# A change to a kernel

A Trainium2 kernel in raw Bass for eight cores. Each change is traced through the code before it is run; then its result is given, and at the end why.

## The inputs

From the reference program:

~~~python
D_MODEL = 1024
BATCH = 16
SEQ = 2048
DEPTH = 2
N_META = 16
BLOCK = 128
PAD_FRONT = BLOCK - N_META
ATT_HEADS = 8
ATT_KV_HEADS = 2
ATT_HEAD_DIM = 64
ATT_WIDTH = ATT_HEADS * ATT_HEAD_DIM
ATT_KV_WIDTH = ATT_KV_HEADS * ATT_HEAD_DIM
WINDOW = 128
N_BUCKETS = 32
MAX_EXACT = N_BUCKETS // 2
MAX_DISTANCE = 128
RET_HEADS = 4
RET_HEAD_DIM = 128
RET_WIDTH = RET_HEADS * RET_HEAD_DIM
ROT_BASE = 10000.0
CONV_WIDTH = 512
CONV_K = 3
N_BRANCH = 3
BRANCH_WIDTH = 512
SPLITS = (ATT_WIDTH, ATT_KV_WIDTH, ATT_KV_WIDTH, ATT_WIDTH,
          RET_WIDTH, RET_WIDTH, RET_WIDTH, RET_WIDTH,
          CONV_WIDTH, CONV_WIDTH, CONV_WIDTH, CONV_WIDTH,
          N_BRANCH * D_MODEL)
PROJ_WIDTH = 8448
RMS_EPS = 1e-6
GN_EPS = 1e-6
NEG_INF = -1e30
kernel_name = "hybrid_gated_swa_retention_shortconv"
def setup_inputs(seed: int = 0) -> dict:
    key = jax.random.key(seed)
    ks = jax.random.split(key, 10)
    f32 = jnp.float32
    x = jax.random.normal(ks[0], (BATCH, SEQ, D_MODEL), f32)
    meta_tokens = jax.random.normal(ks[1], (N_META, D_MODEL), f32)
    rel_bias = 0.1 * jax.random.normal(ks[2], (N_BUCKETS, ATT_HEADS), f32)
    norm_pre = 1.0 + 0.01 * jax.random.normal(ks[3], (DEPTH, D_MODEL), f32)
    w_in = jax.random.normal(ks[4], (DEPTH, D_MODEL, PROJ_WIDTH), f32) * (D_MODEL ** -0.5)
    conv_w = jax.random.normal(ks[5], (DEPTH, CONV_K, CONV_WIDTH), f32) * (CONV_K ** -0.5)
    attn_sinks = 0.5 * jax.random.normal(ks[6], (DEPTH, ATT_HEADS), f32)
    w_branch = jax.random.normal(ks[7], (DEPTH, N_BRANCH, BRANCH_WIDTH, D_MODEL), f32) * (BRANCH_WIDTH ** -0.5)
    w_out = jax.random.normal(ks[8], (DEPTH, D_MODEL, D_MODEL), f32) * (D_MODEL ** -0.5)
    norm_post = 1.0 + 0.01 * jax.random.normal(ks[9], (DEPTH, D_MODEL), f32)
    return {"x": x, "meta_tokens": meta_tokens, "rel_bias": rel_bias, "norm_pre": norm_pre,
            "w_in": w_in, "conv_w": conv_w, "attn_sinks": attn_sinks, "w_branch": w_branch,
            "w_out": w_out, "norm_post": norm_post}
~~~

## The kernel

This version passes the check below. Parts that the changes do not touch are left out, as marked.

~~~python
import math
from contextlib import ExitStack
import numpy as np
import concourse.bass as bass
import concourse.mybir as mybir
from concourse.bass_utils import run_bass_kernel_spmd
F32 = mybir.dt.float32
BF16 = mybir.dt.bfloat16
I32 = mybir.dt.int32
ALU = mybir.AluOpType
AF = mybir.ActivationFunctionType
AX = mybir.AxisListType
D = 1024
PW = 8448
NM = 16
NEG = -1.0e30
# ... lines 17 to 23 left out
class Buf:
    __slots__ = ("name", "writers", "readers")
    def __init__(self, name=""):
        self.name = name
        self.writers = {}
        self.readers = {}
# ... lines 30 to 34 left out
class Op:
    __slots__ = ("eng", "fn", "waits", "signal", "dma", "order", "sigval", "end")
# ... lines 37 to 44 left out
class Rec:
# ... lines 46 to 49 left out
    def transpose(self, *a, **k):
        self.calls.append(lambda e: e.transpose(*a, **k))
# ... lines 52 to 55 left out
    def tensor_copy(self, *a, **k):
        self.calls.append(lambda e: e.tensor_copy(*a, **k))
    def tensor_tensor(self, *a, **k):
        self.calls.append(lambda e: e.tensor_tensor(*a, **k))
    def tensor_scalar(self, *a, **k):
        self.calls.append(lambda e: e.tensor_scalar(*a, **k))
# ... lines 62 to 71 left out
    def memset(self, *a, **k):
        self.calls.append(lambda e: e.memset(*a, **k))
    def reciprocal(self, *a, **k):
        self.calls.append(lambda e: e.reciprocal(*a, **k))
    def dma_start(self, *a, **k):
        self.calls.append(lambda e: e.dma_start(*a, **k))
    def wait_ge(self, *a, **k):
        self.calls.append(lambda e: e.wait_ge(*a, **k))
# ... lines 80 to 83 left out
class Sched:
# ... lines 85 to 95 left out
    def add(self, eng, fn, reads=(), writes=(), dma=None, end=0.0):
        rec = Rec()
        fn(rec)
        op = Op()
        op.eng = eng
        op.fn = rec.play
        op.waits = []
        op.signal = False
        op.dma = dma
        op.sigval = None
        op.end = end
        if dma is not None:
            dma.count += 16
            op.order = dma.count
        else:
            self.ncomp[eng] += 1
            op.order = self.ncomp[eng]
        seen = self.seen[eng]
        best = {}
        for d in self.deps(reads, writes):
            if d.dma is None and d.eng == "pe" and eng == "pe" and dma is None:
                continue
            if d.dma is not None and d.dma.group and d.dma is dma:
                continue
            key = id(d.dma) if d.dma is not None else d.eng
            order = (1 << 60) if (d.dma is not None and d.dma.group) else d.order
            if seen.get(key, -1) >= order:
                continue
            seen[key] = order
            best[key] = d
        for d in best.values():
            op.waits.append(d)
            d.signal = True
        mykey = id(dma) if dma is not None else eng
        for b in writes:
            if b.readers:
                b.writers = {mykey: op}
                b.readers = {}
            else:
                b.writers[mykey] = op
        for b in reads:
            b.readers[mykey] = op
        self.q[eng].append(op)
        return op
    def emit(self, block, sems):
# ... lines 141 to 148 left out
        for eng in ENGS:
            ops = self.q[eng]
            def body(e, ops=ops, eng=eng):
                for op in ops:
                    for d in op.waits:
                        if d.dma is not None:
                            e.wait_ge(d.dma.sem, d.dma.count if d.dma.group else d.order)
# ... lines 156 to 158 left out
                    if op.dma is not None:
                        ins.then_inc(op.dma.sem, 16)
# ... lines 161 to 163 left out
class Tok:
    __slots__ = ("n", "wait")
    def __init__(self, n=1):
        self.n = n
        self.wait = []
class Pool:
    def __init__(self, items, name):
        self.free = list(items)
        self.name = name
        self.wait = []
        for it in self.free:
            it.pool = self
class Alloc:
    __slots__ = ("pool",)
    def __init__(self, pool):
        self.pool = pool
class Req:
    __slots__ = ("alts", "reads", "writes", "pools", "dma", "slack", "nbytes")
    def __init__(self, alts, reads=(), writes=(), pools=(), dma=None, slack=None, nbytes=0):
        self.alts = alts
        self.reads = list(reads)
        self.writes = list(writes)
        self.pools = pools
        self.dma = dma
        self.slack = slack
        self.nbytes = nbytes
# ... lines 190 to 201 left out
class Weaver:
    def __init__(self, S):
        self.S = S
# ... lines 205 to 211 left out
    def spawn(self, gen, prio, name=""):
        self.n += 1
        f = Flow(gen, prio, self.n, name)
        self.open[self.n] = name
        self.step(f, None)
    def hit(self, tok):
        tok.n -= 1
        if tok.n == 0:
            w, tok.wait = tok.wait, []
            for f in w:
                self.step(f, None)
    def put(self, *items):
        for it in items:
            p = it.pool
            if p.wait:
                f = p.wait.pop(0)
                self.step(f, it)
            else:
                p.free.append(it)
    def step(self, f, val):
        while True:
# ... lines 233 to 238 left out
            if isinstance(r, Tok):
                if r.n <= 0:
                    continue
                r.wait.append(f)
                return
            if isinstance(r, Alloc):
# ... lines 245 to 248 left out
                r.pool.wait.append(f)
# ... lines 250 to 262 left out
        return sorted(pool.free, key=self.avail)[k]
    def est(self, r):
# ... lines 265 to 269 left out
        for p, k in need.items():
            if len(p.free) < k:
                return None
            tp = max(tp, sorted(self.avail(i) for i in p.free)[k - 1] + LAT)
        ds = list(self.S.deps(r.reads, r.writes))
        for a in r.alts:
# ... lines 276 to 280 left out
            for d in ds:
                x = d.end + (lat if (d.eng != eng or d.dma is not None) else (0.0 if eng == "pe" else 0.06))
# ... lines 283 to 287 left out
    def run(self):
        while self.live:
# ... lines 290 to 299 left out
            _, f, (t0, a) = pick
# ... lines 301 to 304 left out
            for p in r.pools:
                it = self.pick(p)
                p.free.remove(it)
                got.append(it)
            eng, fn, dur = a
            if r.dma is not None:
# ... lines 311 to 313 left out
                self.bus = start + r.nbytes / rate
# ... lines 315 to 320 left out
                    self.gaps[f.name] = self.gaps.get(f.name, 0.0) + t0 - self.t["pe"]
                self.t[eng] = end
                self.busy[eng] += dur
            w = r.writes + [it.b for it in got]
            self.S.add(eng, (lambda e, fn=fn, got=got: fn(e, *got)) if got else fn, r.reads, w, r.dma, end)
            self.step(f, got)
# ... lines 327 to 341 stand in the diff
    nf = np.maximum(n, 1).astype(np.float32)
    large = 16 + (np.log(nf / np.float32(16)) / np.float32(math.log(128 / 16)) * np.float32(16)).astype(np.int32)
    large = np.minimum(large, 31)
    return np.where(n < 16, n, large)
def bucket_runs():
    bk = t5_bucket_np(np.arange(128))
    runs = []
    d = 16
    while d < 128:
        e = d
        while e + 1 < 128 and bk[e + 1] == bk[d]:
            e += 1
        runs.append((int(bk[d]), d, e))
        d = e + 1
    return runs
def host_consts(npos):
    half = 64
    lin = np.linspace(0.0, 1.0, half, dtype=np.float32)
    theta = (np.float32(1.0) / np.power(np.float32(10000.0), lin)).astype(np.float32)
    pos = np.arange(npos).astype(np.float32)
    ang = (pos[None, :] * theta[:, None]).astype(np.float32)
    cos = np.cos(ang).astype(np.float32)
    sin = np.sin(ang).astype(np.float32)
    rot = np.stack([np.concatenate([cos, cos], 0), np.concatenate([sin, -sin], 0)], axis=1)
    lg = np.array(LG)
    i = np.arange(128, dtype=np.float64)
    cf = np.zeros((128, 528), np.float32)
    jj = np.arange(128)[:, None]
    ii = np.arange(128)[None, :]
    for h in range(4):
        cf[:, h * 128:(h + 1) * 128] = (ii >= jj) / G128[h]
        cf[:, 512 + h] = np.exp(-i * lg[h]) * (128.0 ** -0.5)
        cf[:, 516 + h] = GN_EPS * np.exp(-2.0 * i * lg[h]) / (G128[h] ** 2)
    ident = np.eye(128, dtype=np.float32)
    return np.ascontiguousarray(rot, dtype=np.float32), cf, ident
W_TILES = [
# ... lines 378 to 382 left out
for _d in range(8):
    W_TILES.append(("m%d" % _d, [(5376 + g * 1024 + _d * 128, 5376 + g * 1024 + (_d + 1) * 128) for g in G_ORDER]))
def tile_plan():
    plan = {}
    off = 0
    for nm, rs in W_TILES:
        n = sum(b - a for a, b in rs)
        plan[nm] = (8, n, off)
        off += 8 * 128 * n
    for q in range(4):
        plan["b%d" % q] = (12, 256, off)
        off += 12 * 128 * 256
    for h in range(2):
        plan["o%d" % h] = (8, 512, off)
        off += 8 * 128 * 512
    return plan, off
def pack_weights(w_in, w_branch, w_out):
    depth = w_in.shape[0]
    plan, total = tile_plan()
    out = np.empty((depth, total), np.float32)
    for l in range(depth):
        for nm, rs in W_TILES:
            kc, n, off = plan[nm]
            t = np.concatenate([w_in[l][:, a:b] for a, b in rs], axis=1)
            out[l, off:off + 1024 * n] = t.reshape(8, 128, n).transpose(1, 0, 2).ravel()
        for q in range(4):
            kc, n, off = plan["b%d" % q]
            t = w_branch[l][:, :, q * 256:(q + 1) * 256].reshape(12, 128, n)
            out[l, off:off + 12 * 128 * n] = t.transpose(1, 0, 2).ravel()
        for h in range(2):
            kc, n, off = plan["o%d" % h]
# ... lines 414 to 419 stand in the diff
    nc = bass.Bass("TRN2", target_bir_lowering=False)
    S = Sched()
    W = Weaver(S)
    SL = nblk * 128
    nck = nblk // NB
    CW = NB * 128
    plan, total = tile_plan()
    def din(name, shape):
        return nc.dram_tensor(name, list(shape), F32, kind="ExternalInput").ap()
    x_d = din("x", [nseq, SL, D])
    meta_d = din("meta_tokens", [NM, D])
# ... lines 431 to 437 stand in the diff
    cf_d = din("c_f32", [128, 528])
    id_d = din("c_ident", [128, 128])
    out_d = nc.dram_tensor("out", [nseq, SL, D], F32, kind="ExternalOutput").ap()
    wb_h = nc.dram_tensor("w_bf16", [depth, total], BF16)
    xs_d = nc.dram_tensor("xs", [max(depth - 1, 1), nseq, SL, D], F32).ap()
    xm_d = nc.dram_tensor("xm", [max(depth - 1, 1), NM, D], F32).ap()
    G_h = nc.dram_tensor("Gscr", [8, 128, 384], F32)
    es = ExitStack()
    with es:
        cnt = [0]
        def sb(shape, dt, name):
            cnt[0] += 1
            nm = "%s_%d" % (name, cnt[0])
            return TB(es.enter_context(nc.sbuf_tensor(nm, list(shape), dt)), Buf(nm))
        def sem(name):
            cnt[0] += 1
            return es.enter_context(nc.semaphore("%s_%d" % (name, cnt[0])))
        def dsem(name, group=False):
            return DmaSem(sem(name), group)
        def pool(n, shape, dt, name, nsem=0):
            items = [sb(shape, dt, name) for _ in range(n)]
            for it in items:
                it.sems = [dsem("d_" + name) for _ in range(nsem)]
# ... lines 461 to 463 left out
        for k in range(8):
            ps_items.append(TB(es.enter_context(nc.psum_tensor("ps%d" % k, [128, 512], F32)), Buf("ps%d" % k)))
        PS = Pool(ps_items, "psum")
        cf = sb([128, 528], F32, "cf")
        ident = sb([128, 128], BF16, "ident")
        maskT = cf.t[:, 0:512]
        gk_tok = cf.t[:, 512:516]
        epsT = cf.t[:, 516:520]
        bias = sb([128, 8, 256], BF16, "bias")
        sink = sb([128, depth * 8], F32, "sink")
        nsink = sb([128, depth * 8], F32, "nsink")
        wcv = sb([128, depth, 3, 4], F32, "wcv")
        gpre = sb([128, D], F32, "gpre")
        gpost = sb([128, D], F32, "gpost")
        gsem = [dsem("d_g") for _ in range(2)]
        rot = sb([128, 2, CW], F32, "rot")
        rot_sem = dsem("d_rot")
        rotm = sb([128, 2, NM], F32, "rotm")
# ... lines 482 to 484 left out
        hTm_p = pool(1, [128, 8, NM], BF16, "hTm")
        c4 = pool(8, [128, 4, CW], BF16, "c4")
        c4m = pool(9, [128, 4, NM], BF16, "c4m")
        Vm = sb([NM, 1, 512], BF16, "Vm")
        kT = sb([128, 2, 128 + CW], BF16, "kT")
        kTm = sb([128, 2, NM], BF16, "kTm")
        Vx = sb([128, NB + 1, 2, 65], BF16, "Vx")
        Vxm = sb([NM, 1, 2, 65], BF16, "Vxm")
        u = sb([128, 4, 2 + CW], BF16, "u")
        um = sb([128, 4, 2 + NM], BF16, "um")
        p_p = pool(2, [128, 4, 256], BF16, "p")
# ... lines 496 to 503 left out
        tm_p = pool(8, [128, CW], BF16, "tm")
        y_p = pool(3, [128, 512], BF16, "y")
        is_p = pool(2, [128, 512], BF16, "isT")
        kt_p = pool(2, [128, 512], BF16, "ktok")
        cc_p = pool(2, [128, CW], BF16, "cc")
        f_p = pool(12, [128, 512], F32, "f")
# ... lines 510 to 556 stand in the diff
            m.l, m.s, m.k, m.meta, m.W, m.nb, m.T = l, None, -1, True, NM, 1, NM
            m.full = l < depth - 1
            cs = []
            for s in range(nseq):
                for k in range(nck):
                    c = Chunk()
                    c.l, c.s, c.k, c.meta, c.W, c.nb, c.T = l, s, k, False, CW, NB, 128
                    c.full = True
                    cs.append(c)
            layers.append((m, cs))
        groups = []
        chunks = []
        for m, cs in layers:
            groups.append([m, cs[0]])
            groups.extend([c] for c in cs[1:])
            chunks.extend([m] + cs)
        for i, c in enumerate(chunks):
            c.i = i
            c.hT_ok = Tok(c.nb)
            c.q_ok = Tok(4)
            c.kv_ok = Tok(5 if not c.meta else 4)
            c.ag_ok = Tok(4)
            c.rk_ok = Tok(4)
            c.rq_ok = Tok(4)
            c.rv_ok = Tok(c.nb)
            c.rg_ok = Tok(4)
            c.br_ok = [Tok(c.nb), Tok(c.nb), Tok(4)]
            c.S_done = Tok(2 * c.nb)
            c.att_n = 2 * c.nb
            c.PV_done = Tok(2 * c.nb)
            c.u_done = Tok(4)
            c.ret_n = 2 * c.nb - 1 if c.meta else 2 * c.nb
            c.Yb = [None] * (c.nb + 1)
            c.Yb_ok = [Tok() for _ in range(c.nb + 1)]
            c.Y_done = Tok()
            c.tm = {}
            c.tm_ok = {(d, g): Tok() for d in range(8) for g in range(3)}
            c.mx_ok = Tok(8)
            c.x_ok = [Tok() for _ in range(c.nb)]
            c.stored = [Buf("xs_%d_%d" % (i, b)) for b in range(c.nb)]
            c.rot_ok = Tok()
            c.rot_n = 8
            c.rot_done = Tok(8)
# ... lines 600 to 602 left out
        gp_ok = [Tok() for _ in range(depth)]
        gp_free = [Tok(sum(c.nb for c in chunks if c.full and c.l == l)) for l in range(depth)]
# ... lines 605 to 613 left out
        def dve(fn, n, reads, writes=(), pools=(), dur=None):
            return Req([("dve", fn, t_dps(n) if dur is None else dur)], reads, writes, pools)
        def act(fn, n, reads, writes=(), pools=(), ptr=0):
            return Req([("act", fn, t_act(n, ptr))], reads, writes, pools)
        def either(fa, fd, n, reads, writes=(), pools=(), nd=None):
            return Req([("act", fa, t_act(n)), ("dve", fd, t_dps(n if nd is None else nd))], reads, writes, pools)
        def copy_alts(out, in_, n, reads, writes, pools=()):
            return either(lambda e: e.copy(out=out, in_=in_), lambda e: e.tensor_copy(out=out, in_=in_), n, reads, writes, pools)
        def rsqrt(dst, src, tmp, rw):
            n = dst.shape[1]
            a, b, c = (tmp.t[0:dst.shape[0], k * n:(k + 1) * n] for k in range(3))
            ai = tmp.t.bitcast(I32)[0:dst.shape[0], 0:n]
# ... lines 626 to 628 left out
                      n, bufs, [tmp.b], dur=q)
            yield dve(lambda e: e.tensor_scalar(out=dst.bitcast(I32), in0=ai, scalar1=-1.0, scalar2=1597463007.0,
                                                op0=ALU.mult, op1=ALU.add), n, bufs, bufs, dur=q)
            for _ in range(2):
                yield dve(lambda e: e.tensor_tensor(out=a, in0=dst, in1=dst, op=ALU.mult), n, bufs, bufs, dur=q)
                yield dve(lambda e: e.tensor_tensor(out=b, in0=a, in1=src, op=ALU.mult), n, bufs, bufs, dur=q)
                yield dve(lambda e: e.tensor_scalar(out=c, in0=b, scalar1=-0.5, scalar2=1.5, op0=ALU.mult, op1=ALU.add),
# ... lines 636 to 649 stand in the diff
                    dst = slot.t[:, 0:sz]
                    if first:
                        src = bass.AP(wp_h, l * total + off, [[sz, 128], [1, sz]])
                        yield Req([("pool", lambda e: e.dma_start(out=dst, in_=src), 0.0)], [], [slot.b], dma=slot.sems[0],
                                  nbytes=sz * 256)
                        bb = wb_b.setdefault((l, nm), Buf("wb"))
                        bsrc = bass.AP(wb_h, l * total + off, [[sz, 128], [1, sz]])
                        box = w_tok(gi, nm)
                        box[1] = slot
                        yield Req([("sp", lambda e: e.dma_start(out=bsrc, in_=dst), 0.0)], [slot.b], [bb], dma=slot.sems[2],
                                  nbytes=sz * 256)
                        W.hit(box[0])
                    else:
                        bsrc = bass.AP(wb_h, l * total + off, [[sz, 128], [1, sz]])
                        yield Req([("sp", lambda e: e.dma_start(out=dst, in_=bsrc), 0.0)], [wb_b[(l, nm)]], [slot.b],
                                  dma=slot.sems[1], nbytes=sz * 256)
# ... lines 666 to 671 stand in the diff
            kc, n, off = plan[nm]
            slot = box[1]
            return slot, slot.t[:, 0:kc * n].rearrange("p (a b) -> p a b", a=kc)
        def load_x(c, b, it, s_):
            r = c.T
            if c.l == 0:
                src = meta_d if c.meta else x_d[c.s, (c.k * NB + b) * 128:(c.k * NB + b + 1) * 128, :]
# ... lines 679 to 683 left out
            return Req([("sp", lambda e: e.dma_start(out=it.t[0:r, :], in_=src), 0.0)], rd, [it.b], dma=s_, nbytes=r * 4096)
        def norm_flow():
            lay = -1
            for c in chunks:
                if c.l != lay:
                    lay = c.l
                    yield Req([("sp", lambda e, l=lay: e.dma_start(out=gpre.t[:], in_=npre_d[l:l + 1, :].broadcast_to([128, D])), 0.0)],
                              [], [gpre.b], dma=gsem[0], nbytes=1 << 19)
                    yield dve(lambda e: e.tensor_scalar(out=gpre.t[:], in0=gpre.t[:], scalar1=32.0, scalar2=None, op0=ALU.mult),
                              1024, [gpre.b], [gpre.b])
                c.hT = yield Alloc(hTm_p if c.meta else hT_p)
                r = c.T
                for b0 in range(0, c.nb, 2):
# ... lines 697 to 699 left out
                    for b in bs:
                        if c.l > 0:
                            yield by_key[(c.l - 1, c.s, c.k)].x_ok[b]
                        it = yield Alloc(x_p)
                        yield load_x(c, b, it, it.sems[0])
                        xs.append(it)
                    st = yield Alloc(sm_p)
                    tmp = yield Alloc(sm_p)
                    hs = []
                    for j in range(nbb):
                        hh = yield Alloc(h_p)
                        hs.append(hh)
# ... lines 712 to 714 left out
                    yield dve(lambda e: e.tensor_scalar(out=st.t[0:r, 2:2 + nbb], in0=st.t[0:r, 0:nbb], scalar1=1024.0 * RMS_EPS,
                                                        scalar2=None, op0=ALU.add), 2, [st.b], [st.b], dur=0.16)
                    yield from rsqrt(st.t[0:r, 4:4 + nbb], st.t[0:r, 2:2 + nbb], tmp, [st.b])
                    for j in range(nbb):
                        hh = hs[j]
                        yield dve(lambda e, j=j, hh=hh: e.scalar_tensor_tensor(
                            out=hh.t[0:r, :], in0=xs[j].t[0:r, :], scalar=st.t[0:r, 4 + j:5 + j], in1=gpre.t[0:r, :],
                            op0=ALU.mult, op1=ALU.mult), 1100, [xs[j].b, st.b, gpre.b], [hh.b])
                        W.put(xs[j])
                        W.spawn(norm_out(c, bs[j], hh), 2, "norm_out")
# ... lines 725 to 888 left out
        def load_rot(c):
# ... lines 890 to 896 left out
            yield Req([("sp", lambda e: e.dma_start(out=rot.t[:], in_=rot_d[:, :, p0:p0 + CW]), 0.0)], [], [rot.b], dma=rot_sem,
                      nbytes=1 << 19)
            W.hit(c.rot_ok)
        def proj_flow():
            for gi, grp in enumerate(groups):
# ... lines 902 to 950 left out
                for c in grp:
                    c.V = Vm if c.meta else (yield Alloc(c4))
                    for b in range(c.nb):
                        (ps,) = yield Req([("pe", lambda e, ps, c=c, b=b: proj_tok(c, slot, wv, b, 0, 512, 0, ps)(e), t_mm(8, 512))],
                                          [slot.b, c.hT.b], pools=(PS,), slack=0.15)
                        W.spawn(ev_rv(c, b, ps), 1, "ev_rv")
                    W.spawn(ret_state(c), 0, "ret_state")
                    if c.full:
                        W.spawn(ret_out(c), 0, "ret_out")
                W.put(slot)
                for nm in ("ag", "rg"):
                    slot, wv = yield from w_take(gi, nm)
                    for c in grp:
                        if not c.full:
                            continue
                        dst = yield Alloc(c4m if c.meta else c4)
                        if nm == "ag":
# ... lines 968 to 970 left out
                        for ct in range(4):
                            (ps,) = yield proj(c, slot, wv, ct * 128)
                            W.spawn(ev_gate(c, ct, ps, dst, c.ag_ok if nm == "ag" else c.rg_ok), 1, "ev_gate")
                    W.put(slot)
                for c in grp:
                    W.spawn(halo(c), 1, "halo")
                wcc, vcc = yield from w_take(gi, "cc")
                wcx, vcx = yield from w_take(gi, "cx")
                for c in grp:
                    for ct in range(4):
                        (ps,) = yield proj(c, wcc, vcc, ct * 128)
                        W.spawn(ev_cc(c, ct, ps), 1, "ev_cc")
                        (ps,) = yield proj(c, wcx, vcx, ct * 128)
                        W.spawn(ev_cx(c, ct, ps), 1, "ev_cx")
                W.put(wcc, wcx)
                slot, wv = yield from w_take(gi, "cg")
                for c in grp:
                    if not c.full:
                        continue
                    c.cga = yield Alloc(c4m if c.meta else c4)
                    for ct in range(4):
                        (ps,) = yield proj(c, slot, wv, ct * 128)
                        W.spawn(ev_gate(c, ct, ps, c.cga, c.cg_ok), 1, "ev_gate")
                W.put(slot)
                slot, wv = yield from w_take(gi, "cb")
                for c in grp:
                    if not c.full:
                        continue
                    for ct in range(4):
                        (ps,) = yield proj(c, slot, wv, ct * 128)
                        W.spawn(ev_cb(c, ct, ps), 1, "ev_cb")
                W.put(slot)
                for d in range(8):
                    slot, wv = yield from w_take(gi, "m%d" % d)
                    for c in grp:
                        if not c.full:
                            continue
                        for i, g in enumerate(G_ORDER):
                            (ps,) = yield proj(c, slot, wv, i * 128)
                            W.spawn(ev_tm(c, d, g, ps), 1, "ev_tm")
                    W.put(slot)
                for c in grp:
                    W.put(c.hT)
# ... lines 1014 to 1024 stand in the diff
                for k in range(4):
                    ins = e.transpose(out=v[:, k * r:(k + 1) * r], in_=ya.t[0:r, k * 128:(k + 1) * 128], identity=ident.t[0:r, 0:r])
# ... lines 1027 to 1033 stand in the diff
            W.put(ps)
            W.hit(c.br_ok[0])
        def attn_half(c, b, g, ya, done):
            r = c.T
            first = (not c.meta) and c.k == 0 and b == 0
            if c.meta:
                kv, k0, nk, kbs = kTm, 0, NM, [(0, NM, Vxm, 0)]
                b0 = 128
            elif first:
                kv, k0, nk, kbs = kT, 128 - NM, 128 + NM, [(0, NM, Vx, 0), (NM, 128, Vx, 1)]
                b0 = 128 - NM
# ... lines 1045 to 1050 stand in the diff
                    for hh in range(2):
                        p0 = hh * 64
                        sl = g if hh == 0 else 1 - g
                        ins = e.matmul(sc[hh].t[0:r, cc * 256:cc * 256 + nk],
                                       lhsT=c.qT.t[p0:p0 + 64, 2 * g + cc, b * 128:b * 128 + r],
                                       rhs=kv.t[p0:p0 + 64, sl, k0:k0 + nk], start=True, stop=True)
                return ins
            s0, s1 = yield Req([("pe", fn, t_mm(2, 256) + 0.1)], [c.qT.b, kv.b], pools=(PS, PS))
            sc = (s0, s1)
            W.hit(c.S_done)
# ... lines 1061 to 1068 stand in the diff
                    out=ss.t[0:r, :, 0:nk], in0=sc[hh].t[0:r, :].rearrange("p (a b) -> p a b", a=2)[:, :, 0:nk],
                    in1=bias.t[0:r, 4 * g + hh:4 * g + hh + 3:2, b0:b0 + nk], op=ALU.add), 2 * nk, [sc[hh].b, bias.b], pools=(ssb_p,))
                W.put(sc[hh])
                ss2.append(ss)
            for hh in range(2):
                yield dve(lambda e: e.tensor_reduce(out=st.t[0:r, 2 * hh:2 * hh + 2], in_=ss2[hh].t[0:r, :, 0:nk], axis=AX.X, op=ALU.max),
                          2 * nk, [ss2[hh].b], [st.b], dur=t_dsb(2 * nk))
            yield dve(lambda e: e.scalar_tensor_tensor(
                out=st.t[0:r, 20:24].rearrange("p (a b) -> p b a", a=2), in0=st.t[0:r, 0:4].rearrange("p (b a) -> p b a", b=2),
                scalar=-1.0, in1=nsink.t[0:r, c.l * 8 + 4 * g:c.l * 8 + 4 * g + 4].rearrange("p (a b) -> p b a", a=2),
                op0=ALU.mult, op1=ALU.min), 4, [st.b, nsink.b], [st.b], dur=0.18)
            for j in range(4):
                hh, cc = j % 2, j // 2
                yield act(lambda e: e.activation(out=p.t[0:r, j, 0:nk], in_=ss2[hh].t[0:r, cc, 0:nk], func=AF.Exp, scale=1.0,
                                                 bias=st.t[0:r, 20 + j:21 + j]), nk, [ss2[hh].b, st.b], [p.b], ptr=1)
            W.put(*ss2)
            yield dve(lambda e: e.tensor_tensor(out=st.t[0:r, 4:8], in0=st.t[0:r, 20:24],
                                                in1=sink.t[0:r, c.l * 8 + 4 * g:c.l * 8 + 4 * g + 4], op=ALU.add),
                      4, [st.b, sink.b], [st.b], dur=0.16)
            yield act(lambda e: e.activation(out=st.t[0:r, 8:12], in_=st.t[0:r, 4:8], func=AF.Exp), 4, [st.b], [st.b])
            def fnt(e, ps):
                v = ps.t.bitcast(BF16)
                for j in range(4):
                    for i, (o, n, _, _) in enumerate(kbs):
# ... lines 1093 to 1095 left out
            (ps,) = yield Req([("pe", fnt, t_mm(8, 128))], [p.b, ident.b], pools=(PS,))
            W.put(p)
            pT = yield Alloc(pT_p)
            if c.meta or first:
                for i, (o, n, _, _) in enumerate(kbs):
# ... lines 1101 to 1112 left out
            (ps,) = yield Req([("pe", fnv, t_mm(8, 65))], [pT.b, (Vxm if c.meta else Vx).b], pools=(PS,))
# ... lines 1114 to 1116 left out
            yield dve(lambda e: e.tensor_tensor(out=st.t[0:r, 12:16].unsqueeze(2), in0=ov[:, :, 64:65],
                                                in1=st.t[0:r, 8:12].unsqueeze(2), op=ALU.add), 4, [ps.b, st.b], [st.b], dur=0.2)
            yield dve(lambda e: e.reciprocal(out=st.t[0:r, 16:20], in_=st.t[0:r, 12:16]), 4, [st.b], [st.b], dur=0.2)
            yield dve(lambda e: e.tensor_tensor(out=ya.t[0:r, g * 256:(g + 1) * 256].rearrange("p (g c) -> p g c", g=4),
                                                in0=ov[:, :, 0:64],
                                                in1=st.t[0:r, 16:20].unsqueeze(2).broadcast_to([r, 4, 64]), op=ALU.mult),
# ... lines 1123 to 1184 left out
        def ret_out(c):
# ... lines 1186 to 1198 left out
            yield dve(lambda e: e.tensor_tensor(
                out=mv.t[0:r, 0:n].rearrange("p (a b) -> p a b", b=4), in0=var.rearrange("p (a b) c -> p a (b c)", b=4),
                in1=epsT[0:r].unsqueeze(1).broadcast_to([r, c.nb, 4]), op=ALU.add), n, [st.b, cf.b], [mv.b], dur=0.18)
            tmp = yield Alloc(sm_p)
            yield from rsqrt(mv.t[0:r, 16:16 + n], mv.t[0:r, 0:n], tmp, [mv.b])
            W.put(tmp)
            left = Tok(c.nb)
            for b in range(c.nb):
                W.spawn(ret_fin(c, b, osb[b], st, mv, left), 0, "ret_fin")
            yield left
            W.put(st, mv)
        def ret_block(c, b, st, osb, fin):
# ... lines 1211 to 1216 left out
            (ps,) = yield Req([("pe", fn, t_mm(4, 128))], [c.krT.b, c.qrT.b], pools=(PS,))
            iT = yield Alloc(is_p)
            pv = ps.t[0:r, :].rearrange("p (h c) -> p h c", h=4)[:, :, 0:r]
            iv = iT.t[0:r, :].rearrange("p (h c) -> p h c", h=4)[:, :, 0:r]
            yield dve(lambda e: e.tensor_tensor(out=iv, in0=pv, in1=maskT[0:r].rearrange("p (h c) -> p h c", h=4)[:, :, 0:r],
                                                op=ALU.mult), 512, [ps.b, cf.b], [iT.b])
# ... lines 1223 to 1235 left out
            (ps,) = yield Req([("pe", fn2, t_mm(8, 128))], [iT.b, c.V.b, c.qrT.b] + ([yb.b] if cross else []), pools=(PS,))
# ... lines 1237 to 1240 left out
            (o,) = yield act(lambda e, o: e.copy(out=o.t[0:r, :], in_=ps.t[0:r, :]), 512, [ps.b], pools=(f_p,))
            W.put(ps)
            osb[b] = o
            bn = yield Alloc(sm_p)
# ... lines 1245 to 1253 left out
        def ret_fin(c, b, o, st, mv, left):
            r = c.T
            yr = yield Alloc(y_p)
            for h in range(4):
                k = b * 4 + h
                yield dve(lambda e, h=h, k=k: e.tensor_scalar(
                    out=yr.t[0:r, h * 128:(h + 1) * 128], in0=o.t[0:r, h * 128:(h + 1) * 128],
                    scalar1=st.t[0:r, 2 * k:2 * k + 1], scalar2=mv.t[0:r, 16 + k:17 + k], op0=ALU.subtract, op1=ALU.mult),
# ... lines 1262 to 1267 stand in the diff
                    ins = e.transpose(out=v[:, k * r:(k + 1) * r], in_=yr.t[0:r, k * 128:(k + 1) * 128], identity=ident.t[0:r, 0:r])
# ... lines 1269 to 1275 stand in the diff
            W.put(ps)
            W.hit(c.br_ok[1])
        def mix(c, d, g, ps, pg, ok):
            n = c.W
            tm = c.tm[(d, g)]
            (x,) = yield dve(lambda e, x: e.scalar_tensor_tensor(out=x.t[:, 0:n], in0=tm.t[:, 0:n], scalar=1.0, in1=ps.t[:, 0:n],
                                                                 op0=ALU.add, op1=ALU.mult), n, [tm.b, ps.b], pools=(f_p,))
# ... lines 1283 to 1285 left out
        def mix_sum(c, d, pg, ok2, ok3):
# ... lines 1287 to 1289 left out
            yield Req([("pool", lambda e: e.tensor_tensor(out=pg[a].t[:, 0:n], in0=pg[a].t[:, 0:n], in1=pg[b].t[:, 0:n], op=ALU.add),
# ... lines 1291 to 1294 left out
            yield Req([("pool", lambda e: e.tensor_tensor(out=dst, in0=pg[a].t[:, 0:n], in1=pg[e_].t[:, 0:n], op=ALU.add),
# ... lines 1296 to 1298 left out
        def load_gpost():
            for l in range(depth):
                if l:
                    yield gp_free[l - 1]
                yield Req([("sp", lambda e: e.dma_start(out=gpost.t[:], in_=npost_d[l:l + 1, :].broadcast_to([128, D])), 0.0)],
                          [], [gpost.b], dma=gsem[1], nbytes=1 << 19)
                yield dve(lambda e: e.tensor_scalar(out=gpost.t[:], in0=gpost.t[:], scalar1=32.0, scalar2=None, op0=ALU.mult),
                          1024, [gpost.b], [gpost.b])
                W.hit(gp_ok[l])
        def out_flow():
            for gi, grp in enumerate(groups):
                cs = [c for c in grp if c.full]
                for c in cs:
                    yield c.tm_ok[(0, G_ORDER[0])]
                    c.mx = []
                    for _ in range(2):
                        c.mx.append((yield Alloc(c4m if c.meta else c4)))
                for q in range(4):
                    slot, wv = yield from w_take(gi, "b%d" % q)
                    for dd in range(2):
                        d = 2 * q + dd
                        for c in cs:
                            pg = {}
                            ok2, ok3 = Tok(2), Tok(3)
                            for i, g in enumerate(G_ORDER):
# ... lines 1324 to 1331 left out
                                (ps,) = yield Req([("pe", fn, t_mm(4, c.W))], [slot.b, br.b], pools=(PS,))
                                W.spawn(mix_both(c, d, g, ps, pg, ok2, ok3, i), 1, "mix")
                            W.spawn(mix_sum(c, d, pg, ok2, ok3), 1, "mix_sum")
# ... lines 1335 to 1339 left out
                for c in cs:
                    yield c.mx_ok
                    for b0 in range(0, c.nb, 2):
# ... lines 1343 to 1346 left out
                        for j, b in enumerate(bs):
                            for half in range(2):
# ... lines 1349 to 1355 left out
                                W.spawn(out_ev(c, ps, sq, j, half, zs, ev), 1, "out_ev")
                        W.spawn(out_fin(c, bs, sq, zs, ev), 1, "out_fin")
# ... lines 1358 to 1371 left out
        def copy_alts_f(ps, r):
            return Req([("act", lambda e, z: e.copy(out=z.t[0:r, :], in_=ps.t[0:r, :]), t_act(512)),
                        ("dve", lambda e, z: e.tensor_copy(out=z.t[0:r, :], in_=ps.t[0:r, :]), t_dps(512))], [ps.b], [], (f_p,))
        def out_fin(c, bs, sq, zs, ev):
# ... lines 1376 to 1379 left out
            yield dve(lambda e: e.scalar_tensor_tensor(out=sq.t[0:r, 4:4 + nbb].unsqueeze(2), in0=sv[:, :, 0:1],
                                                       scalar=16.0 * 1024.0 * RMS_EPS, in1=sv[:, :, 1:2], op0=ALU.add, op1=ALU.add),
                      4, [sq.b], [sq.b], dur=0.16)
            tmp = yield Alloc(sm_p)
# ... lines 1384 to 1386 left out
            for j, b in enumerate(bs):
                xr = yield Alloc(x_p)
                yield load_x(c, b, xr, xr.sems[0])
                for half in range(2):
                    z = zs[(j, half)]
                    hs = slice(half * 512, (half + 1) * 512)
                    yield dve(lambda e, z=z, j=j, hs=hs: e.scalar_tensor_tensor(
                        out=z.t[0:r, :], in0=z.t[0:r, :], scalar=sq.t[0:r, 8 + j:9 + j], in1=gpost.t[0:r, hs],
                        op0=ALU.mult, op1=ALU.mult), 512, [z.b, sq.b, gpost.b], [z.b])
                    yield Req([("pool", lambda e, z=z, hs=hs, xr=xr: e.tensor_tensor(out=xr.t[0:r, hs], in0=z.t[0:r, :], in1=xr.t[0:r, hs],
                                                                              op=ALU.add), t_pool(512)),
                               ("dve", lambda e, z=z, hs=hs, xr=xr: e.tensor_tensor(out=xr.t[0:r, hs], in0=z.t[0:r, :], in1=xr.t[0:r, hs],
                                                                             op=ALU.add), t_dsb(512) + 0.4)], [z.b, xr.b], [xr.b])
                    W.put(z)
                last = c.l == depth - 1
                rows = slice((c.k * NB + b) * 128, (c.k * NB + b + 1) * 128)
                if last:
                    dst = out_d[c.s, rows, :]
                    ob = Buf("out")
                    out_bs.append(ob)
# ... lines 1407 to 1409 left out
                yield Req([("sp", lambda e, xr=xr, dst=dst: e.dma_start(out=dst, in_=xr.t[0:r, :]), 0.0)], [xr.b], [ob],
                          dma=xr.sems[1], nbytes=r * 4096)
                W.put(xr)
                W.hit(c.x_ok[b])
                W.hit(gp_free[c.l])
            W.put(sq)
        namesA = [nm for nm, _ in W_TILES]
# ... lines 1417 to 1423 stand in the diff
        W.run()
        LAST[0] = W
        S.add("sp", lambda e: e.wait_ge(sems["sp"], 0), reads=out_bs)
        SBUF_LEFT[0] = nc.sbuf_bytes_remaining
        with nc.allow_non_contiguous_dma(reason="small constant loads"):
            with nc.Block() as block:
                S.emit(block, sems)
# ... lines 1431 to 1438 left out
def kernel(x, meta_tokens, rel_bias, norm_pre, w_in, conv_w, attn_sinks, w_branch, w_out, norm_post):
    x = np.ascontiguousarray(np.asarray(x, dtype=np.float32))
    B, SL, _ = x.shape
    depth = int(np.asarray(norm_pre).shape[0])
    nseq = B // N_CORES
    nc = _get_program((nseq, SL // 128, depth))
    rot, cf, ident = host_consts(NM + SL)
    shared = {
        "meta_tokens": np.ascontiguousarray(np.asarray(meta_tokens, np.float32)),
# ... lines 1448 to 1454 stand in the diff
    }
    in_maps = []
    for c in range(N_CORES):
        m = dict(shared)
        m["x"] = x[c * nseq:(c + 1) * nseq]
        in_maps.append(m)
    res = run_bass_kernel_spmd(nc, in_maps, core_ids=list(range(N_CORES)))
    return np.concatenate([np.asarray(r["out"]) for r in res.results], axis=0).astype(np.float32)
~~~

## The check

Each version is built for the chip and then run in the instruction-level simulator with its race detector on. The run must end, and the outputs must be finite and agree with the reference within bounds. A version can fail by a data race, a semaphore race, a deadlock, NaN or inf, wrong values, a read of memory that it has not written, or a refusal by the build. The simulator fills memory that was never written with NaN and refuses most reads of bytes that still belong to an earlier tile.

## Change 1, to the kernel above

~~~diff
--- before.py
+++ after.py
@@ -327,15 +327,15 @@
         if self.open:
             raise RuntimeError("flows left waiting: " + ", ".join(sorted(set(self.open.values()))))
 def t_act(n, ptr=0):
-    return 0.19 + n * 0.000833 + 0.09 * ptr
+    return 0.17 + n * 0.00082 + 0.08 * ptr
 def t_dps(n):
     return (n + 150) / 960.0
 def t_dsb(n):
-    return (n + 70) / 960.0
+    return (n + 110) / 960.0
 def t_pool(n):
     return 0.1 + n * 0.0023
 def t_mm(k, n):
-    return k * max(0.066, n / 1950.0 + 0.003)
+    return k * max(0.098, n / 2230.0 + 0.003)
 def t5_bucket_np(d):
     d = np.asarray(d)
     n = np.maximum(d, 0)
@@ -414,6 +414,9 @@
             t = w_out[l][:, h * 512:(h + 1) * 512].reshape(8, 128, n)
             out[l, off:off + 8 * 128 * n] = t.transpose(1, 0, 2).ravel()
     return out
+def pack_conv(conv_w):
+    w = np.asarray(conv_w, np.float32)
+    return np.ascontiguousarray(w.reshape(w.shape[0], 3, 4, 128).transpose(3, 0, 1, 2).reshape(128, -1))
 class Chunk:
     pass
 def build_program(nseq=2, nblk=16, depth=2):
@@ -431,7 +434,7 @@
     relb_d = din("rel_bias", [32, 8])
     npre_d = din("norm_pre", [depth, D])
     wp_h = nc.dram_tensor("w_packed", [depth, total], F32, kind="ExternalInput")
-    convw_d = din("conv_w", [depth, 3, 512])
+    convw_d = din("conv_w", [128, depth * 12])
     sinks_d = din("attn_sinks", [depth, 8])
     npost_d = din("norm_post", [depth, D])
     rot_d = din("c_rot", [128, 2, NM + SL])
@@ -510,47 +513,47 @@
         sm_p = pool(12, [128, 48], F32, "sm")
         d_init = dsem("d_init", group=True)
         d_ident = dsem("d_ident")
-        bst = f_p.free[:2]
-        Lr, rbT = f_p.free[2], f_p.free[3]
+        su = [f_p.free.pop() for _ in range(4)]
+        bst = su[:2]
+        Lr, rbT = su[2:]
+        d_rb = dsem("d_rb")
         d_G = dsem("d_G", group=True)
         d_b = [dsem("d_b") for _ in range(2)]
         G_b = Buf("G")
-        S.add("sp", lambda e: e.dma_start(out=rbT.t[0:8, 0:32], in_=relb_d.rearrange("b h -> h b")), writes=[rbT.b], dma=d_init)
-        S.add("sp", lambda e: e.dma_start(out=cf.t[:], in_=cf_d), writes=[cf.b], dma=d_init)
-        S.add("sp", lambda e: e.dma_start(
+        S.add("act", lambda e: e.dma_start(out=rbT.t[0:8, 0:32], in_=relb_d.rearrange("b h -> h b")), writes=[rbT.b], dma=d_rb)
+        S.add("act", lambda e: e.dma_start(out=rotm.t[:], in_=rot_d[:, :, 0:NM]), writes=[rotm.b], dma=d_init)
+        S.add("act", lambda e: e.dma_start(out=cf.t[:], in_=cf_d), writes=[cf.b], dma=d_init)
+        S.add("act", lambda e: e.dma_start(
             out=sink.t[:], in_=sinks_d.rearrange("l h -> (l h)").rearrange("(o n) -> o n", o=1).broadcast_to([128, depth * 8])),
             writes=[sink.b], dma=d_init)
-        for l in range(depth):
-            for k in range(3):
-                S.add("sp", lambda e, l=l, k=k: e.dma_start(
-                    out=wcv.t[:, l, k, :], in_=convw_d[l, k].rearrange("(c p) -> p c", p=128)),
-                    writes=[wcv.b], dma=d_init)
-        S.add("sp", lambda e: e.dma_start(out=rotm.t[:], in_=rot_d[:, :, 0:NM]), writes=[rotm.b], dma=d_init)
+        S.add("act", lambda e: e.dma_start(out=wcv.t[:].rearrange("p a b c -> p (a b c)"), in_=convw_d), writes=[wcv.b], dma=d_init)
         S.add("pool", lambda e: e.dma_start(out=ident.t[:], in_=id_d), writes=[ident.b], dma=d_ident)
-        S.add("dve", lambda e: e.tensor_scalar(out=nsink.t[:], in0=sink.t[:], scalar1=-1.0, scalar2=None, op0=ALU.mult),
-              reads=[sink.b], writes=[nsink.b])
-        S.add("dve", lambda e: e.memset(Lr.t[0:8, :], NEG), writes=[Lr.b])
-        for d in range(16):
-            S.add("dve", lambda e, d=d: e.tensor_copy(out=Lr.t[0:8, 255 - d:256 - d], in_=rbT.t[0:8, d:d + 1]),
-                  reads=[rbT.b], writes=[Lr.b])
-        for (bk, dlo, dhi) in bucket_runs():
-            n = dhi - dlo + 1
-            S.add("dve", lambda e, bk=bk, dhi=dhi, n=n: e.tensor_copy(
-                out=Lr.t[0:8, 255 - dhi:255 - dhi + n], in_=rbT.t[0:8, bk:bk + 1].broadcast_to([8, n])),
-                reads=[rbT.b], writes=[Lr.b])
-        S.add("sp", lambda e: e.dma_start(
-            out=bass.AP(G_h, 0, [[128 * 384, 8], [384, 128], [1, 384]]),
-            in_=bass.AP(Lr.t, 0, [[512, 8], [0, 128], [1, 384]])), reads=[Lr.b], writes=[G_b], dma=d_G)
-        for h in range(8):
-            st = bst[h % 2]
-            S.add("sp", lambda e, h=h, st=st: e.dma_start(
-                out=st.t[:, 0:256], in_=bass.AP(G_h, h * 128 * 384 + 127, [[383, 128], [1, 256]])),
-                reads=[G_b], writes=[st.b], dma=d_b[h % 2])
-            S.add("dve", lambda e, h=h, st=st: e.tensor_copy(out=bias.t[:, h, :], in_=st.t[:, 0:256]),
-                  reads=[st.b], writes=[bias.b])
         S.add("dve", lambda e: e.memset(Vx.t[:], 1.0), writes=[Vx.b])
         S.add("dve", lambda e: e.memset(Vxm.t[:], 1.0), writes=[Vxm.b])
         S.add("dve", lambda e: e.memset(um.t[:], 0.0), writes=[um.b])
+        bias_ok = Tok()
+        def setup():
+            yield Req([("dve", lambda e: e.tensor_scalar(out=nsink.t[:], in0=sink.t[:], scalar1=-1.0, scalar2=None, op0=ALU.mult), 0.2)],
+                      [sink.b], [nsink.b])
+            yield Req([("pool", lambda e: e.memset(Lr.t[0:8, :], NEG), 0.5)], [], [Lr.b])
+            for d in range(16):
+                yield Req([("pool", lambda e: e.tensor_copy(out=Lr.t[0:8, 255 - d:256 - d], in_=rbT.t[0:8, d:d + 1]), 0.15)],
+                          [rbT.b], [Lr.b])
+            for (bk, dlo, dhi) in bucket_runs():
+                n = dhi - dlo + 1
+                yield Req([("pool", lambda e: e.tensor_copy(out=Lr.t[0:8, 255 - dhi:255 - dhi + n],
+                                                            in_=rbT.t[0:8, bk:bk + 1].broadcast_to([8, n])), 0.15)], [rbT.b], [Lr.b])
+            yield Req([("sp", lambda e: e.dma_start(
+                out=bass.AP(G_h, 0, [[128 * 384, 8], [384, 128], [1, 384]]),
+                in_=bass.AP(Lr.t, 0, [[512, 8], [0, 128], [1, 384]])), 0.0)], [Lr.b], [G_b], dma=d_G, nbytes=6 << 20)
+            for h in range(8):
+                st = bst[h % 2]
+                yield Req([("sp", lambda e: e.dma_start(
+                    out=st.t[:, 0:256], in_=bass.AP(G_h, h * 128 * 384 + 127, [[383, 128], [1, 256]])), 0.0)],
+                    [G_b], [st.b], dma=d_b[h % 2], nbytes=1 << 17)
+                yield Req([("pool", lambda e: e.tensor_copy(out=bias.t[:, h, :], in_=st.t[:, 0:256]), 0.5)], [st.b], [bias.b])
+            W.put(*bst, Lr, rbT)
+            W.hit(bias_ok)
         layers = []
         for l in range(depth):
             m = Chunk()
@@ -636,14 +639,18 @@
                           n, bufs, bufs, dur=q)
                 yield dve(lambda e: e.tensor_tensor(out=dst, in0=dst, in1=c, op=ALU.mult), n, bufs, bufs, dur=q)
         wb_b = {}
+        done_cast = []
+        d_cast = [dsem("d_cast") for _ in range(4)]
         w_box = {}
         def w_tok(grp, nm):
             return w_box.setdefault((grp, nm), [Tok(), None])
         def loader(ring, names):
             for gi, grp in enumerate(groups):
                 l = grp[0].l
-                first = len(grp) > 1
+                first = len(grp) > 1 and l == 0
                 for nm in names:
+                    if l:
+                        yield cast_ok[(l, nm)]
                     kc, n, off = plan[nm]
                     sz = kc * n
                     slot = yield Alloc(ring)
@@ -666,6 +673,21 @@
                         box = w_tok(gi, nm)
                         box[1] = slot
                         W.hit(box[0])
+        cast_ok = {(l, nm): Tok() for l in range(depth) for nm in plan}
+        def caster():
+            for l in range(1, depth):
+                for nm in namesA + namesB:
+                    gi = (l - 1) * (len(groups) // depth) + 1
+                    g_, k_ = divmod(len(done_cast), len(W_TILES) // 2)
+                    done_cast.append(nm)
+                    yield w_tok(min(gi + g_, l * (len(groups) // depth) - 1), W_TILES[2 * k_ + 1][0])[0]
+                    kc, n, off = plan[nm]
+                    sz = kc * n
+                    bb = wb_b.setdefault((l, nm), Buf("wb"))
+                    yield Req([("pool", lambda e: e.dma_start(out=bass.AP(wb_h, l * total + off, [[sz, 128], [1, sz]]),
+                                                              in_=bass.AP(wp_h, l * total + off, [[sz, 128], [1, sz]])), 0.0)],
+                              [], [bb], dma=d_cast[len(done_cast) % 4], nbytes=sz * 256)
+                    W.hit(cast_ok[(l, nm)])
         def w_take(gi, nm):
             box = w_tok(gi, nm)
             yield box[0]
@@ -1014,11 +1036,13 @@
         def attn(c, b):
             yield c.q_ok
             yield c.kv_ok
+            yield bias_ok
             ya = yield Alloc(y_p)
             done = Tok(2)
             for g in range(2):
                 W.spawn(attn_half(c, b, g, ya, done), 0, "attn_half")
             yield done
+            yield c.ag_ok
             r = c.T
             def fn(e, ps):
                 v = ps.t.bitcast(BF16)
@@ -1027,7 +1051,6 @@
                 return ins
             (ps,) = yield Req([("pe", fn, t_mm(4, 128))], [ya.b, ident.b], pools=(PS,))
             W.put(ya)
-            yield c.ag_ok
             src = ps.t.bitcast(BF16)[:, 0:4 * r].rearrange("p (a b) -> p a b", a=4)
             dst = c.sag.t[:, :, b * 128:b * 128 + r]
             yield dve(lambda e: e.tensor_tensor(out=dst, in0=src, in1=dst, op=ALU.mult), 4 * r, [ps.b, c.sag.b], [c.sag.b])
@@ -1045,6 +1068,8 @@
             else:
                 kv, k0, nk, kbs = kT, b * 128, 256, [(0, 128, Vx, b), (128, 128, Vx, b + 1)]
                 b0 = 0
+            st = yield Alloc(sm_p)
+            p = yield Alloc(p_p)
             def fn(e, s0, s1):
                 sc = (s0, s1)
                 for cc in range(2):
@@ -1061,8 +1086,6 @@
             c.att_n -= 1
             if c.att_n == 0:
                 W.put(c.qT)
-            st = yield Alloc(sm_p)
-            p = yield Alloc(p_p)
             ss2 = []
             for hh in range(2):
                 (ss,) = yield dve(lambda e, ss: e.tensor_tensor(
@@ -1262,6 +1285,7 @@
                     64, [o.b, st.b, mv.b], [yr.b])
             W.put(o)
             W.hit(left)
+            yield c.rg_ok
             def fn(e, ps):
                 v = ps.t.bitcast(BF16)
                 for k in range(4):
@@ -1269,7 +1293,6 @@
                 return ins
             (ps,) = yield Req([("pe", fn, t_mm(4, 128))], [yr.b, ident.b], pools=(PS,))
             W.put(yr)
-            yield c.rg_ok
             src = ps.t.bitcast(BF16)[:, 0:4 * r].rearrange("p (a b) -> p a b", a=4)
             dst = c.srg.t[:, :, b * 128:b * 128 + r]
             yield dve(lambda e: e.tensor_tensor(out=dst, in0=src, in1=dst, op=ALU.mult), 4 * r, [ps.b, c.srg.b], [c.srg.b])
@@ -1417,7 +1440,9 @@
         namesB = ["b%d" % q for q in range(4)] + ["o0", "o1"]
         W.spawn(loader(ringA, namesA), 1, "loadA")
         W.spawn(loader(ringB, namesB), 2, "loadB")
+        W.spawn(setup(), 0, "setup")
         W.spawn(load_gpost(), 1, "gpost")
+        W.spawn(caster(), 3, "cast")
         W.spawn(norm_flow(), 1, "norm")
         W.spawn(proj_flow(), 5, "proj")
         W.spawn(out_flow(), 1, "out")
@@ -1448,7 +1473,7 @@
         "rel_bias": np.ascontiguousarray(np.asarray(rel_bias, np.float32)),
         "norm_pre": np.ascontiguousarray(np.asarray(norm_pre, np.float32)),
         "w_packed": pack_weights(np.asarray(w_in, np.float32), np.asarray(w_branch, np.float32), np.asarray(w_out, np.float32)),
-        "conv_w": np.ascontiguousarray(np.asarray(conv_w, np.float32)),
+        "conv_w": pack_conv(conv_w),
         "attn_sinks": np.ascontiguousarray(np.asarray(attn_sinks, np.float32)),
         "norm_post": np.ascontiguousarray(np.asarray(norm_post, np.float32)),
         "c_rot": rot, "c_f32": cf, "c_ident": ident,
~~~

### Trace

1. Hunks in order.
- `t_act`, `t_dsb`, `t_mm`: only durations used by the weaver's estimates, so the chosen order moves.
- `pack_conv` with `convw_d` now `[128, depth * 12]`: layout of the conv weights, buffer `wcv`.
- Set-up: four `f_p` items popped (`bst`, `Lr`, `rbT`); constant loads move to "act"; new `d_rb`; `nsink`, `Lr` and `bias` work moves into a flow `setup()`, mostly on Pool; new `bias_ok`.
- `loader`: `first` now asks `l == 0`; layers above 0 yield `cast_ok[(l, nm)]`. New `caster()` with four semaphores `d_cast`, DRAM regions of `wb_h`.
- `attn`, `ret_fin`: gate tokens `ag_ok`, `rg_ok` awaited before the PSUM transpose. `attn_half`: `st`, `p` allocated before the score matmul.
- Spawns of `setup` and `caster`; host map for `conv_w`.

2. Timing formulas. `Weaver.run` uses them to choose order, and `S.add` takes only `end` from them. Waits come from `self.deps(reads, writes)`, so wrong durations cannot remove a wait. Closed by `for d in self.deps(reads, writes):`.

3. Conv layout. The old load put `convw[l, k, c*128+p]` at `wcv[p, l, k, c]`. The new host code reshapes to (l, 3, 4, 128) and transposes by (3, 0, 1, 2), giving [p, l, k, c]. For depth 2 that is 24 columns on both sides, and `wcv.t[:].rearrange("p a b c -> p (a b c)")` walks l, k, c in the same order. The values agree.

4. Set-up DMAs on "act". Group `d_init` now counts rotm, cf, sink and wcv: 4 × 16 = 64. A reader waits `d.dma.count if d.dma.group`, which is 64, the complete count, so mixed increments do no harm. None of the four has a dependency before it. ACT is a HWDGE issuer in the Trainium skill's DMA page and these are plain copies. `rbT` has `d_rb` alone, 16. Readers of `rbT.b` wait 16.

5. `Lr` on Pool. Memset on partitions 0:8, then 16 single-column copies for d = 0..15 (columns 255 down to 240), then bucket runs. All lie in partitions 0 to 7, which one Q7 core owns. Each copy reads `rbT.b`. The body of `deps` is left out, so whether it adds a write-after-write wait is not visible. The DMA to `G_h` reads `Lr.b`, whose last Pool writer gives the wait. Could a late-bound `d` or `h` in the lambdas be wrong? `S.add` runs `fn(rec)` while the generator is suspended at the yield, so the value is the current one.

6. Bias staging. h=0 uses `bst[0]` with `d_b[0]` to 16; h=1 uses `d_b[1]`; h=2 writes `bst[0]` again and must wait for the Pool copy of h=0, which read `st.b` and itself waited 16. So the second increment of `d_b[0]` starts only after the first count was consumed. h=7 is the same with `d_b[1]` at 64. `bias` is read only after `yield bias_ok`, and the op lists `bias.b` as read. `nsink` is written by the first yield of the same flow, before `bias_ok`.

7. Return of the four buffers. They were popped from `f_p.free`, their `pool` is `f_p`, and `W.put(*bst, Lr, rbT)` returns them. A later writer of `Lr` sees the group DMA among `Lr.b.readers`. Eight `f_p` items remain until then, and `setup` needs none of them. Closed.

8. Token cycle between `loader` and `caster`? For l=1 the caster waits `w_tok(min(gi+g_, ...), W_TILES[2*k_+1][0])`, a tile of a layer-0 group, capped at the last layer-0 group. `k_` is below `len(W_TILES)//2`, so index `2*k_+1` stays in range. Layer-0 loaders wait for no `cast_ok`. No cycle.

9. Gate tokens earlier. `attn` holds a `y_p` item (three exist) while waiting for `ag_ok`, where it formerly held a PSUM bank also. Could the three items be held by a later chunk while an earlier chunk's `ret_fin` needs one to free the `c4` item wanted for `sag`? It needs that earlier chunk's retention to lag through its own conv and eight m tiles. The freeing lines of `c4` are left out, so this stays possible but unlikely. Holding `st`, `p` before the score matmul shortens PSUM holding.

10. Cast DMA. Source F32, destination BF16, issued from "pool": casting is a SWDGE feature, and each side names each element once. The destination buffer is `wb_b[(l, nm)]`, the same key that the loader lists as its read. `yield cast_ok` guarantees that the key and writer exist first. So the data dependency is recorded.

11. Which semaphore does it use? `dma=d_cast[len(done_cast) % 4]`, after the append: cast 1 uses index 1, cast 2 index 2, cast 3 index 3, cast 4 index 0, cast 5 index 1 again. `dsem("d_cast")` is not a group. In `add`, `dma.count += 16; op.order = dma.count`: cast 1 has order 16, cast 5 order 32, cast 9 order 48. Layer 1's reader of cast 1 emits `wait_ge(d_cast[1], 16)`, the reader of cast 5 emits 32.

12. Is cast 5 held until cast 1 has landed? Its Req has reads `[]` and writes `[bb]`, where `bb` is a fresh `Buf` per (l, nm). `deps` is called with those two lists only, and nothing in `add` adds the earlier DMA of the same semaphore. The token yielded before each cast orders only the weaver's bookkeeping and emits no wait. Other Pool instructions between them may wait on compute or loads, but the only readers of a `wb` buffer of layer 1 are layer 1's own loads. Thus casts 1, 5, 9 and onward may be in flight together.

13. Does queue order rescue this? All casts are issued from the Pool queue, but the Trainium skill's DMA page says that sixteen SDMA engines finish independently, and that with two DMAs in flight on one semaphore a wait for the first's count can be met by the second's early increments. So `wait_ge(d_cast[1], 16)` can be filled partly by cast 5, while part of cast 1 is outstanding. Only a wait for the total of a semaphore is exact. With 8 m tiles plus 6 B tiles plus the other W tiles, each of the four semaphores carries several casts, so intermediate waits exist for certain.

14. Comparison with the other reused semaphores: a weight slot's `sems[0]` is reused only after the slot's store and matmuls have read the slot; `gsem[0]` after the reader of `gpre`; `d_b` by step 6. `d_cast` is the only non-group semaphore whose successive increments lack a completed read between them.

15. Forecast. Layouts, set-up flow and cast dependency hold up. The certain structural fault is the shared `d_cast` count: waits at 16, 32, 48 can be met by different casts' increments. The race detector should report a semaphore race first; stale `w_bf16` reads would be its consequence. The `y_p` stall is second and only possible. The remaining doubt is whether the detector treats same-queue Pool DMAs as ordered.

Verdict before the run: it fails with a semaphore race (chance of passing: 33 in 100).

### Result

The version failed with a semaphore race.

~~~text
SemaphoreRace: SP (I-38803) waits for semaphore $139 d_cast_145 >= 16, which can be met by Pool (I-36359) (incremented it to 16) and also by Pool (I-36602) (incremented it to 96): on hardware the wait may pass after either.
~~~

## Trying a fix

Steps 12 and 13 found it: I-36359 and I-36602 are Pool casts on one `d_cast` semaphore, nothing orders the one reaching 96 after SP's wait for 16. Each cast must wait for its predecessor on that semaphore; the four semaphores are kept.

~~~diff
--- before.py
+++ after.py
@@ -642,4 +642,5 @@
         done_cast = []
         d_cast = [dsem("d_cast") for _ in range(4)]
+        cast_b = [Buf("cast") for _ in range(4)]
         w_box = {}
         def w_tok(grp, nm):
@@ -687,5 +688,6 @@
                     yield Req([("pool", lambda e: e.dma_start(out=bass.AP(wb_h, l * total + off, [[sz, 128], [1, sz]]),
                                                               in_=bass.AP(wp_h, l * total + off, [[sz, 128], [1, sz]])), 0.0)],
-                              [], [bb], dma=d_cast[len(done_cast) % 4], nbytes=sz * 256)
+                              [cast_b[len(done_cast) % 4]], [bb, cast_b[len(done_cast) % 4]],
+                              dma=d_cast[len(done_cast) % 4], nbytes=sz * 256)
                     W.hit(cast_ok[(l, nm)])
         def w_take(gi, nm):
~~~

Each cast now reads the marker that the previous cast on its semaphore wrote, so Pool waits for that cast's full count before issuing the next. The 96 then comes after the counted 16. No semaphore or SBUF is added. The waited casts depend on nothing later, so no cycle arises. The new dependency can move the weaver's order, which could expose the `y_p` stall of step 9, and a fault behind the race may still show; both look small. Chance of passing: 87 in 100.

The patched version passed the check.

The run confirms the patch: Pool now waits for each cast before issuing the next on its `d_cast` semaphore, and neither the race nor a fault behind it shows. The patched version was not run on a chip. The patch cures the fault. It gives up overlap between casts on one semaphore, and Pool's later work waits too; casts on different semaphores may still overlap. That a read of `cast_b` yields its last writer rests on the left-out body of `deps`.

## Why change 1 failed

The rule that decides the case is in the message, and the Trainium skill's DMA page states it for hardware: engines finish independently, and two DMAs in flight on one semaphore can fill an earlier count. A wait for an intermediate count is safe where each DMA that it does not count is ordered after the wait, or after the full increments that the wait does count; here the later casts were ordered after neither. On a chip, SP could load `wb_h` bytes not yet written: harm by the skill page, not run.

The starting kernel had no `caster`: its layer-1 casts used `slot.sems[0]`, and the store and matmuls reading the slot separated reuses.

The trace in hindsight. Steps 11 to 13 decided it: the semaphore choice, the empty reads and the partial-count rule match the message. One sentence of step 13 is too strong: "Only a wait for the total of a semaphore is exact". The patched version still waits for intermediate counts and passes, because its casts on one semaphore are ordered.

Step 9 is false in "where it formerly held a PSUM bank also": formerly `W.put(ya)` came before `yield c.ag_ok`, so only the PSUM bank was held there; now only the `y_p` item is held. The allocations behind the `y_p` stall it names stand unchanged in the patched version, which completed its run.

Step 15's doubt is settled for this case: the detector does not take the increments of these same-queue Pool casts on one `d_cast` semaphore as ordered. Steps 5 and 9 rested partly on left-out lines (`deps`, the `c4` releases).

To carry over. When DMAs that rotate over a few non-group semaphores write fresh buffers, check that each one is ordered after the completion of the previous DMAs on its semaphore, or after every wait that counts only those; issue order on the Pool queue does not supply that order.
